# A change to a kernel

A Trainium2 kernel in raw Bass. Each change is traced through the code before it is run; then its result is given, and at the end why.

## The inputs

From the reference program:

~~~python
D_MODEL = 1024
BATCH = 1
SEQ = 128
DEPTH = 1
DEC_BATCH = 1
DEC_SEQ = 512
PAST_LEN = 128
GRID_W = 64
EPS = 1e-6
POOL_WIDTH = 256
POOL_GROUPS = 4
POOL_WINDOWS = (2, 4, 8, 16)
HYENA_WIDTH = 256
HYENA_BANDS = 16
HYENA_EMB = 1 + 2 * HYENA_BANDS
HYENA_FFN = 64
SCONV_WIDTH = 256
NA_HEADS = 8
NA_HEAD_DIM = 64
NA_WIDTH = NA_HEADS * NA_HEAD_DIM
NA_ROWS = 8
NA_COLS = 16
QBLK_COLS = 16
KBLK_COLS = 32
CTX_QBLK = 128
N_BRANCH = 4
IN_WIDTH = POOL_WIDTH + 3 * HYENA_WIDTH + 3 * SCONV_WIDTH + 3 * NA_WIDTH
MOE_GROUPS = 4
MOE_EXPERTS_PER_GROUP = 8
MOE_TOP_K = 2
MOE_D_FF = 256
kernel_name = 'hybrid_dit_step'
~~~

The reference program's inputs, by name, type and shape:

~~~text
x_prompt: float32 [1, 128, 1024]
x_sample: float32 [1, 512, 1024]
cache_k: float32 [1, 1, 128, 8, 64]
cache_v: float32 [1, 1, 128, 8, 64]
c: float32 [1, 1024]
c_ctx: float32 [1024]
w_ada: float32 [1, 1024, 6144]
b_ada: float32 [1, 6144]
norm_mix: float32 [1, 1024]
w_in: float32 [1, 1024, 3328]
w_gate: float32 [1, 1024, 4096]
b_gate: float32 [1, 4096]
pool_w: float32 [1, 4, 64, 64]
pool_scale: float32 [1, 256]
hyena_conv: float32 [1, 3, 768]
hyena_f1: float32 [1, 33, 64]
hyena_fb1: float32 [1, 64]
hyena_f2: float32 [1, 64, 64]
hyena_fb2: float32 [1, 64]
hyena_f3: float32 [1, 64, 256]
hyena_freq: float32 [1, 64]
hyena_decay: float32 [1, 256]
hyena_bias: float32 [1, 256]
sconv_w: float32 [1, 3, 256]
na_rpb: float32 [1, 8, 15, 31]
w_br_a: float32 [1, 256, 1024]
w_br_b: float32 [1, 256, 1024]
w_br_c: float32 [1, 256, 1024]
w_br_d: float32 [1, 512, 1024]
w_out: float32 [1, 1024, 1024]
norm_ffn: float32 [1, 1024]
w_route_group: float32 [1, 1024, 4]
b_route_group: float32 [1, 4]
w_route_exp: float32 [1, 4, 1024, 8]
b_route_exp: float32 [1, 4, 8]
w_e_gate: float32 [1, 4, 8, 1024, 256]
w_e_up: float32 [1, 4, 8, 1024, 256]
w_e_down: float32 [1, 4, 8, 256, 1024]
norm_final: float32 [1024]
~~~

## The kernel

This version passes the check below. Parts that the changes do not touch are left out, as marked.

~~~python
from contextlib import ExitStack
import numpy as np
import concourse.bass as bass
from concourse import mybir
F32 = mybir.dt.float32
U32 = mybir.dt.uint32
I32 = mybir.dt.int32
ALU = mybir.AluOpType
ACT = mybir.ActivationFunctionType
AX = mybir.AxisListType
P = 128
D = 1024
KD = D // P
TC, TL = 128, 512
T = TC + TL
NT = T // P
GRID_W = 64
HEADS, HD = 8, 64
NG, NE, FF = 4, 8, 256
EXPERTS = NG * NE
# ... lines 21 to 26 left out
WPAD = LPAD + TL + PAD
NBL, NBC = 3 * TL // 4, 3 * TC // 4
# ... lines 29 to 35 left out
CHUNK = [[(64, 128, 1), (0, 64, 4)], [(0, 128, 1), (128, 128, 2)], [(0, 128, 2), (128, 128, 3)],
         [(0, 128, 3), (128, 64, 5)]]
CAP = 64
HD2 = D // 2
BLOCKS = -(-T // CAP)
# ... lines 41 to 47 stand in the diff
    RANKS += _narrow[3 * _i:3 * _i + 3] + [FIXED + _i]
RANKS += _narrow[3 * (WIDE - FIXED):]
# ... lines 50 to 55 stand in the diff
V_CHUNKS = (11, 12)
CHUNK_OF = {at // P + i: c for c, at in enumerate(CHUNKS) if c < 11 for i in range(2)}
SLOT = {t: n % 8 for n, t in enumerate([2, 3, 4, 5, 6, 7, 8, 9, 10, 11, 12, 13, 0, 1])}
BRANCHES = [(0, 0, 2), (2, 2, 2), (1, 1, 2), (3, 3, 4)]
# ... lines 60 to 66 left out
CB = layout([("ident", P), ("ones", P), ("before", P), ("negdist", NT), ("gid", NG),
             ("eid", NE), ("slot0", EXPERTS), ("pair", 2 * NT), ("invwin", 2), ("edge", 2 * 4 * PAD),
             ("eps", 1), ("thr", BLOCKS - 1), ("blk", 2 * (BLOCKS - 1)), ("iota", NOV), ("half", 1), ("half_", 1), ("place", 2 * CAP), ("key", EXPERTS),
             ("keycol", 1), ("ranks", EXPERTS), ("fold", 2)])
CV = layout([("b_ada", 48), ("norm_mix", 8), ("b_gate", 32), ("norm_ffn", 8), ("pool_scale", 2),
             ("hyena_bias", 2), ("hyena_conv", 18), ("sconv_w", 6), ("fb1", 1), ("fb2", 1), ("freq", 1)])
def constants():
    f = np.float32
    blob = np.zeros((P, CB["_"][1]), f)
    def put(name, v):
        blob[:v.shape[0], CB[name][0]:CB[name][1]] = v
    i = np.arange(P)
    put("ident", np.eye(P))
    put("ones", np.ones((P, P)))
    put("before", i[:, None] < i[None, :])
# ... lines 82 to 85 left out
    put("slot0", np.tile(np.arange(EXPERTS) * float(LIST), (P, 1)))
    put("pair", np.stack([s * T + t * P + i for s in range(2) for t in range(NT)], 1))
# ... lines 88 to 90 left out
    for s, L in enumerate((TC, TL)):
        for side in range(2):
            t = np.arange(PAD) + side * (L - PAD)
            w = win[:, :, None]
            cnt = np.clip(t - w // 2 + w, 0, L) - np.clip(t - w // 2, 0, L)
# ... lines 96 to 101 left out
    put("iota", np.tile(np.arange(NOV), (P, 1)))
# ... lines 103 to 109 left out
    put("ranks", np.tile(np.array(RANKS, f), (P, 1)))
# ... lines 111 to 132 left out
    lists = np.full((EXPERTS, LIST), 2.0 * NPAIR, f)
# ... lines 134 to 141 left out
def make_steps():
# ... lines 143 to 171 left out
    for t in range(NT):
        s += [("out", t)]
        if t >= 1:
            s += [("hT", t - 1)]
# ... lines 176 to 182 stand in the diff
assert len(AT) == len(STEPS)
def loads_of(step):
    k = step[0]
    if k == "ada":
# ... lines 187 to 202 left out
RING, HELD = 4, 2
SLOTF = 2048
# ... lines 205 to 221 left out
def build(nc, I, O):
    with ExitStack() as ctx:
        def sb(name, n, parts=P, dt=F32):
            return ctx.enter_context(nc.sbuf_tensor(name, [parts, n], dt))
        def sem(name):
            return ctx.enter_context(nc.semaphore(name))
# ... lines 228 to 237 left out
        RA = sb("hT_region", KD * T)
        RR = sb("ring_region", (RING + HELD) * SLOTF)
        RY = sb("mixer_region", 6 * T)
        RQ = sb("qkv_region", 12 * T)
        RP = sb("padded_region", 8 * WPAD)
        RD = sb("dft_region", 8 * NBL + 2 * NBC + 6 * TL + 2 * TC)
        RB = sb("bias_region", 1792)
        RH = sb("hyena_region", 8800)
        def c_(name, parts=P):
            return cb[0:parts, CB[name][0]:CB[name][1]]
# ... lines 248 to 304 left out
        junk = RY[:, 2 * D:3 * D]
# ... lines 306 to 308 left out
        wroute = RP[:, 0:KD * 36].rearrange("p (k n) -> p k n", k=KD)
        rbias = RP[:, 288:324]
        lg = RP[:, 324:504].rearrange("p (t n) -> p t n", t=NT)
        b0 = 504
        def take(n):
            nonlocal b0
            b0 += n
            return RP[:, b0 - n:b0]
        m32 = take(160).rearrange("p (t g e) -> p t g e", t=NT, g=NG)
        selA = take(160).rearrange("p (t g e) -> p t g e", t=NT, g=NG)
        selB = take(160).rearrange("p (t g e) -> p t g e", t=NT, g=NG)
# ... lines 320 to 323 left out
        slotf = take(10)
        rankf = take(10)
        fl5 = take(2 * (BLOCKS - 1))
        ovs = take(NOV * (BLOCKS - 1))
        ovr = take(2 * NOV + 1)
        ovi = sb("further_lists", 2 * NOV + 1)
        cnt = take(2)
        idx = [RB[:, EXPERTS * b:EXPERTS * (b + 1)] for b in range(2)]
        idxo = RB[:, 64:66]
        slotu = RB[:, 70:80]
        idsel = RB[:, 128:448].rearrange("p (n e) -> p n e", e=EXPERTS)
        ranked = RB[:, 448:608].rearrange("p (t e) -> p t e", e=EXPERTS)
        idxT = RB[0:EXPERTS, 1056:1312]
        perm = RB[0:EXPERTS, 736:768]
        keys = RB[0:EXPERTS, 768:800]
# ... lines 339 to 345 stand in the diff
        hid_d = nc.dram_tensor("h2_pairs", [NPAIR, D], F32, kind="Internal").ap()
        out_d = nc.dram_tensor("moe_pairs", [NPAIR, D], F32, kind="Internal").ap()
        rpb_d = nc.dram_tensor("rpb_by_column", [HEADS * RPB_R, QC, 2 * QC], F32, kind="Internal").ap()
        val_d = nc.dram_tensor("latent_values", [TL, HEADS * HD], F32, kind="Internal").ap()
        list_d = nc.dram_tensor("slot_lists", [EXPERTS * LIST, 1], F32, kind="Internal").ap()
        psum_full = [sem(f"psum_full{i}") for i in range(4)]
        psum_free = [sem(f"psum_free{i}") for i in range(4)]
        ring_full = [sem(f"ring_full{i}") for i in range(RING + HELD)]
# ... lines 354 to 361 stand in the diff
        bias_in = [sem(f"bias_in{i}") for i in range(2)]
        x_again, kv_out, y_out = sem("x_again"), sem("kv_out"), sem("y_out")
        dve_own, act_own, pool_own = sem("dve_own"), sem("act_own"), sem("pool_own")
        (vec_done, scT_done, ssq_done, rms_done, xn_done, mod1_done, modulated, ident_in, rows_cleared, sin_in, sin_out, env_done, filt_done,
         abs_done, conv_done, u_done, hs_done, ysp_done, ya_pooled, yb_done, yc_done, padded_read, bias_ready01,
         bias_ready, exp_in, exp_out, merged_add, orow_done, mod_done, x1_done, ssq2_done, rms2_done,
         h2a_done, h2_done, gexp_in, gexp_out, mask_done, slots_done, flags_done, sel_done, list_ready) = (
            sem(n) for n in ("vec_done", "scT_done", "ssq_done", "rms_done", "xn_done", "mod1_done", "modulated", "ident_in", "rows_cleared", "sin_in",
# ... lines 370 to 373 left out
                             "mask_done", "slots_done", "flags_done", "sel_done", "list_ready"))
        def ps(step):
            return pair_ps[AT[step] % 4]
        def computed(eng, step):
            eng.wait_ge(psum_full[AT[step] % 4], AT[step] // 4 + 1)
        def drained(eng, step):
            eng.wait_ge(psum_free[AT[step] % 4], AT[step] // 4 + 1)
        def frees(ins, step):
            ins.then_inc(psum_free[AT[step] % 4], 1)
# ... lines 383 to 386 left out
        class Own:
            def __init__(self, eng, s):
                self.eng, self.s, self.n = eng, s, 0
            def put(self, ins):
                self.n += 1
                ins.then_inc(self.s, 1)
            def wait(self):
                self.eng.wait_ge(self.s, self.n)
# ... lines 395 to 405 stand in the diff
        xg = [RY[:, HD2 * i:HD2 * (i + 1)] for i in range(BUFS)]
        sil, hid, hidT = ([RY[:, 2 * D + P * (2 * n + i):2 * D + P * (2 * n + i + 1)] for i in range(2)]
                          for n in range(3))
        xgT = [RP[:, 2 * D + HD2 * i:2 * D + HD2 * (i + 1)].rearrange("p (k h b) -> p k h b", k=4, h=2)
               for i in range(2)]
        yg = [RP[:, 3 * D + HD2 * i:3 * D + HD2 * (i + 1)] for i in range(BUFS)]
        w_full = [sem(f"expert_weights{i}") for i in range(SETS)]
        wd_full = [sem(f"expert_second_weights{i}") for i in range(SETS)]
        xg_full = [sem(f"gathered{i}") for i in range(BUFS)]
        y_sent = [sem(f"scattered{i}") for i in range(BUFS)]
        xT_full, xT_free, gu_full, gu_free, dn_full, dn_free, sil_done, ht_full, ht_free, ids_ready = (
            sem(n) for n in ("moe_x_turned", "moe_x_drained", "moe_up_full", "moe_up_free", "moe_down_full",
# ... lines 418 to 423 stand in the diff
        fin_d = [RR[:, 2 * D * i:2 * D * (i + 1)].rearrange("p (s d) -> p s d", s=2) for i in range(NT)]
        fin_in = [sem(f"pair_rows_in{t}") for t in range(NT)]
        fin_first, fin_sum, fin_g2, fin_sq, fin_rms, fin_done = (
            sem(f"final_{n}") for n in ("first", "sum", "g2", "x2", "rms", "done"))
        block = ctx.enter_context(nc.Block())
        def n_further(eng):
            eng.wait_ge(list_ready, 1)
            return eng.value_load(ovi[0:1, 2 * NOV:2 * NOV + 1].bitcast(I32), min_val=0, max_val=NOV)
        @block.sync
        def _(sp):
            w_in, w_gate, w_out, w_ada = I["w_in"][0], I["w_gate"][0], I["w_out"][0], I["w_ada"][0]
            sp.dma_start(cb[:, 0:P], I["blob"][:, 0:P]).then_inc(ident_in, 16)
            sp.dma_start(cb[:, P:], I["blob"][:, P:]).then_inc(blob_in, 16)
            sp.dma_start(xrow[:, 0, :], I["x_prompt"][0]).then_inc(x_in, 16)
            sp.dma_start(xrow[:, 1:NT, :], I["x_sample"][0].rearrange("(t p) d -> p t d", p=P)).then_inc(x_in, 16)
            for name, _ in LOADS:
                at_slot, _, reader = PLACE[name]
                if reader:
                    computed(sp, reader)
                slot, landed = ring[at_slot], ring_full[at_slot]
                if name[0] in ("branch", "wout"):
                    src = w_out if name[0] == "wout" else [I["w_br_a"], I["w_br_c"], I["w_br_b"], I["w_br_d"]][name[1]][0]
                    at = 2 * P * name[-1]
                    sp.dma_start(slot.rearrange("p (k n) -> p k n", k=2),
                                 src[at:at + 2 * P, :].rearrange("(k p) n -> p k n", p=P)
                                 ).then_inc(landed, 16)
                else:
                    if name[0] == "ada":
                        src, at = w_ada, 512 * name[1] + CW_ * name[2]
                    elif name[0] == "win":
                        src, at = w_in, CHUNKS[name[1]]
                    else:
                        src, at = w_gate, D * BRANCHES[name[1]][1] + CW_ * name[2]
                    sp.dma_start(slot.rearrange("p (k n) -> p k n", k=KD),
                                 src[:, at:at + CW_].rearrange("(k p) n -> p k n", p=P)
                                 ).then_inc(landed, 16)
                if name == ("branch", 3, 1):
                    computed(sp, ("O", 4 * NT - 1))
                    sp.wait_ge(kv_out, 32)
                    sp.dma_start(x1[:, 0, :], I["x_prompt"][0]).then_inc(x_again, 16)
                    sp.dma_start(x1[:, 1:NT, :], I["x_sample"][0].rearrange("(t p) d -> p t d", p=P)
# ... lines 465 to 467 left out
            wd = I["w_e_down"].rearrange("l g e (k p) n -> (l g e) p k n", p=P)
            def load_one(dst, src, e, done):
                sp.dma_start(dst, src[e] if isinstance(e, int) else
                             src[bass.ds(e, 1)].rearrange("a p k n -> (a p) k n")).then_inc(done, 16)
            def load_up(e, s, done):
# ... lines 473 to 493 stand in the diff
                    sp.wait_ge(dn_full, END[pos - 1 - SETS] + 1)
# ... lines 495 to 501 stand in the diff
                with sp.Fori(0, n) as i:
                    sp.wait_ge(dn_full, NBLK + i)
                    e = sp.value_load(ovi[0:1, bass.ds(i, 1)].bitcast(I32), min_val=0, max_val=EXPERTS - 1)
                    load_up(e, 0, ov_w)
                    load_down(e, 0, ov_w)
            sp.wait_ge(scatters_done, 1)
            for t in range(NT):
                for s in range(2):
                    sp.dma_start(fin_d[t][:, s, :], out_d[s * T + t * P:s * T + (t + 1) * P, :]
                                 ).then_inc(fin_in[t], 16)
            for t in range(NT):
                sp.wait_ge(fin_done, t + 1)
                dst = O[0][0] if t == 0 else O[1][0][(t - 1) * P:t * P, :]
                sp.dma_start(dst, x1[:, t, :]).then_inc(y_out, 16)
            sp.wait_ge(y_out, 16 * NT)
            sp.wait_ge(kv_out, 32)
        @block.gpsimd
        def _(pool):
# ... lines 520 to 523 left out
            for name, src in (("b_ada", I["b_ada"][0].rearrange("(r c) -> r c", c=P)),
# ... lines 525 to 532 left out
                pool.dma_start(vrows[0][a:b, :], src).then_inc(vecs_in, 16)
# ... lines 534 to 546 left out
            pool.dma_start(RD[:, :], I["dft"]).then_inc(dft_in, 16)
            pool.dma_start(list_d.rearrange("(e t) a -> e (t a)", e=EXPERTS), I["lists"]).then_inc(list_init, 16)
# ... lines 549 to 554 left out
            def load_bias(h, done):
                for r in range(GR):
                    at = h * RPB_R + RPB_R // 2 - r
                    pool.dma_start(raw[h][QC * r:QC * (r + 1), :].rearrange("p (k c) -> p k c", k=GR),
                                   rpb_d[at:at + GR].rearrange("k q c -> q k c")).then_inc(done, 16)
# ... lines 560 to 606 left out
            def mod_rows():
                computed(pool, ("O", 4 * NT - 1))
                drained(pool, ("rows",))
                pool.dma_start(rows_d, junk[0:64, 0:P]).then_inc(rows_out, 16)
                pool.wait_ge(rows_out, 16)
                rv = rows_d.rearrange("(i k) c -> i (k c)", k=KD)
                for i in range(8):
                    pool.dma_start(rowb[:, i, :], rv[i].partition_broadcast(P)).then_inc(rows_in, 16)
# ... lines 615 to 630 left out
            for t in range(NT):
                k = 0 if t == 0 else 1
                pool.wait_ge(h2a_done, t + 1)
                if t == 0:
                    pool.wait_ge(rows_in, 128)
# ... lines 636 to 646 left out
            def gather(b, idx_ap):
                pool.indirect_dma_start(xg[b], None, hid_rows, bass.IndirectOffsetOnAxis(ap=idx_ap, axis=0),
                                        bounds_check=2 * NPAIR - 1, oob_is_err=False).then_inc(xg_full[b], 16)
            def scatter(b, idx_ap):
                pool.indirect_dma_start(out_rows, bass.IndirectOffsetOnAxis(ap=idx_ap, axis=0), yg[b], None,
                                        bounds_check=2 * NPAIR - 1, oob_is_err=False).then_inc(y_sent[b], 16)
            def rows_of(n):
                pos, b = BLOCK[n]
                return idx[b].bitcast(U32)[:, pos:pos + 1]
            drained(pool, ("perm",))
            pool.wait_ge(h2_out[0], 32 * 3)
# ... lines 658 to 674 stand in the diff
            n = n_further(pool)
            for u in range(BUFS):
                pool.wait_ge(y_sent[u], 16 * USES[u])
            pool.wait_ge(xg_full[0], 16 * USES[0])
            with pool.If(n > 0):
                with pool.Fori(0, n) as i:
                    at = pool.value_load(ovi[0:1, bass.ds(i + NOV, 1)].bitcast(I32), min_val=0,
                                         max_val=EXPERTS * LIST - CAP)
                    for h in range(2):
                        pool.dma_start(idxo[CAP * h:CAP * (h + 1), 0:1], list_d[bass.ds(at, CAP), :]
# ... lines 685 to 687 left out
                    gather(0, idxo[:, 1:2].bitcast(U32))
                    pool.wait_ge(dn_free, i + (NBLK + 1))
                    step_over()
                    scatter(0, idxo[:, 1:2].bitcast(U32))
                    pool.wait_ge(y_sent[0], i * 16 + 16 * (USES[0] + 1))
            pool.sem_inc(scatters_done, 1)
# ... lines 694 to 698 left out
        def _(act):
# ... lines 700 to 702 left out
            def squares():
                act.wait_ge(x_in, 32)
                for t in range(NT):
                    own.put(act.activation(RA[:, D * t:D * (t + 1)], xrow[:, t, :], ACT.Square,
                                           accum_out=ssq[:, t:t + 1]))
                own.wait()
                act.activation(rms, ssq, ACT.Sqrt, bias=c_("eps"), scale=1.0 / D).then_inc(rms_done, 1)
# ... lines 710 to 737 left out
            for st in STEPS:
# ... lines 739 to 816 left out
                elif k == "OT":
                    computed(act, st)
                    n = st[1]
                    frees(act.activation(qT[:, n // NT, P * (n % NT):P * (n % NT + 1)], ps(st)[:, 0:P], ACT.Copy), st)
                elif k == "gate":
# ... lines 822 to 829 left out
                    frees(act.activation(gate[:, n % 2, :], ps(st)[:, W0:1024], ACT.Sigmoid,
                                         bias=v_("b_gate")[:, KD * g + dj:KD * g + dj + 1]), st)
                elif k == "out":
# ... lines 833 to 835 left out
                    act.activation(rms[:, t:t + 1], ssq[:, t:t + 1], ACT.Sqrt, bias=c_("eps"), scale=1.0 / D
                                   ).then_inc(ssq2_done, 1)
                elif k == "hT":
                    t = st[1]
                    computed(act, st)
                    frees(act.activation(hT[:, :, P * t:P * (t + 1)],
                                         ps(st)[:, :].rearrange("p (k t) -> p k t", k=KD), ACT.Copy), st)
                elif k == "pos":
# ... lines 844 to 846 left out
            def turned(n, u):
                act.wait_ge(xT_full, n + 1)
                if not isinstance(n, int) or n >= 2:
                    act.wait_ge(gu_full, n - 1)
                act.activation(xgT[u].rearrange("p k h b -> p (k h b)"), MX[u], ACT.Copy).then_inc(xT_free, 1)
            def silu(n, u):
                act.wait_ge(gu_full, n + 1)
# ... lines 854 to 860 stand in the diff
                if n + 1 < NBLK:
                    turned(n + 1, (n + 1) % 2)
            n = n_further(act)
            with act.If(n > 0):
                with act.Fori(0, n) as i:
                    turned(i + NBLK, 0)
                    silu(i + NBLK, 0)
            for n in range(NT + 2):
# ... lines 869 to 872 left out
                if n >= 2:
# ... lines 874 to 876 left out
                    act.activation(rms[:, t:t + 1], ssq[:, t:t + 1], ACT.Sqrt, bias=c_("eps"), scale=1.0 / D
                                   ).then_inc(fin_rms, 1)
        @block.vector
        def _(dve):
            own = Own(dve, dve_own)
            link, put = own.link, own.put
            ts, tt, stt = dve.tensor_scalar, dve.tensor_tensor, dve.scalar_tensor_tensor
            dve.memset(RD[:, 0:1024], 0.0).then_inc(rows_cleared, 1)
            put(dve.memset(RP[:, :], 0.0))
            def normalise():
                dve.wait_ge(rms_done, 1)
                link(dve.reciprocal(rstd, rms))
                for t in range(NT):
                    ts(xrow[:, t, :], xrow[:, t, :], rstd[:, t:t + 1], None, ALU.mult).then_inc(xn_done, 1)
            def conv3(dst, src, w):
                n = WPAD - 2 * PAD
                link(ts(dst[:, PAD:PAD + n], src[:, PAD - 1:PAD - 1 + n], w[0], None, ALU.mult))
                link(stt(dst[:, PAD:PAD + n], src[:, PAD:PAD + n], w[1], dst[:, PAD:PAD + n], ALU.mult, ALU.add))
# ... lines 895 to 898 left out
            def sine_argument(n, st):
# ... lines 900 to 915 left out
                ts(x, x, lim, -lim, ALU.min, ALU.max).then_inc(sin_in, 1)
# ... lines 917 to 938 left out
            def pool_mixer(j):
# ... lines 940 to 944 left out
                half = slice(64, P)
# ... lines 946 to 1038 left out
            def sum_half(c, h):
# ... lines 1040 to 1054 left out
                dve.sem_inc(ada_summed, 1)
# ... lines 1056 to 1072 left out
            for st in STEPS:
# ... lines 1074 to 1076 left out
                elif k == "f3":
# ... lines 1078 to 1085 left out
                    stt(env[:, ts_:ts_ + n, :], f, -1.0, f, ALU.mult, ALU.max).then_inc(abs_done, 1)
# ... lines 1087 to 1136 left out
                elif k == "rows":
# ... lines 1138 to 1146 left out
                    dve.sem_inc(mod_done, 1)
                    computed(dve, st)
                    frees(dve.tensor_copy(junk[0:64, 0:P], ps(st)[0:64, 0:P]), st)
                elif k == "out":
# ... lines 1151 to 1153 left out
                    if t == 0:
                        dve.wait_ge(rows_in, 128)
                        dve.wait_ge(x_again, 32)
                        dve.wait_ge(rows_out, 16)
# ... lines 1158 to 1174 left out
                elif k == "count":
# ... lines 1176 to 1178 left out
                    def first_max(vals, top, n, ids, scratch, out):
                        link(dve.tensor_reduce(top, vals, AX.X, ALU.max))
                        link(tt(out, vals, top.unsqueeze(2).to_broadcast([P, NT, n]), ALU.is_equal))
                        idb = ids.unsqueeze(1).to_broadcast([P, NT, n])
                        link(tt(scratch, out, idb, ALU.mult))
                        link(dve.tensor_reduce(r5[11], scratch, AX.X, ALU.min))
                        link(tt(out, r5[11].unsqueeze(2).to_broadcast([P, NT, n]), idb, ALU.is_equal))
                    first_max(gl, r5[0], NG, c_("gid"), gx[0], gx[2])
                    link(tt(gx[0], gl, r5[0].unsqueeze(2).to_broadcast([P, NT, NG]), ALU.subtract))
                    for t in range(NT):
                        put(tt(m32[:, t], el[:, t], gx[2][:, t, :].unsqueeze(2).to_broadcast([P, NG, NE]), ALU.mult))
# ... lines 1190 to 1193 left out
                    first_max(ex[0], r5[1], NE, c_("eid"), ex[4], ex[1])
                    link(stt(ex[3], ex[1], -3e38, ex[0], ALU.mult, ALU.add))
                    first_max(ex[3], r5[2], NE, c_("eid"), ex[4], ex[2])
                    tt(r5[3], r5[2], r5[1], ALU.subtract).then_inc(gexp_in, 1)
                    for t in range(NT):
                        g = gx[2][:, t, :].unsqueeze(2).to_broadcast([P, NG, NE])
                        put(tt(selA[:, t], ex[1][:, t, :].unsqueeze(1).to_broadcast([P, NG, NE]), g, ALU.mult))
                        put(tt(selB[:, t], ex[2][:, t, :].unsqueeze(1).to_broadcast([P, NG, NE]), g, ALU.mult))
# ... lines 1202 to 1204 left out
                    link(tt(m32.rearrange(flat), selA.rearrange(flat), selB.rearrange(flat), ALU.add))
# ... lines 1206 to 1209 left out
                    tt(cum[:, 5], cum[:, 4], m[:, 4], ALU.add).then_inc(mask_done, 1)
                    dve.wait_ge(gexp_out, 1)
                    link(dve.tensor_reduce(r5[5], gx[1], AX.X, ALU.add))
                    link(ts(r5[6], r5[4], 1.0, None, ALU.add))
# ... lines 1214 to 1225 stand in the diff
                    put(stt(keys, ps(st)[0:32, 32:64], float(EXPERTS), c_("key", 32), ALU.mult, ALU.add))
                    frees(tt(fl5[0:32, 0:nb], ps(st)[0:32, 0:1].to_broadcast([32, nb]), c_("thr", 32), ALU.is_gt), st)
# ... lines 1228 to 1236 stand in the diff
                    for s, sel in enumerate((selA, selB)):
                        sel3 = sel.rearrange("p t g e -> p t (g e)")
                        link(tt(ranked, sel3, posb, ALU.mult))
                        link(dve.tensor_reduce(rankf[:, NT * s:NT * (s + 1)], ranked, AX.X, ALU.add))
                    for n in range(2 * NT):
                        put(ts(atplace[:, n, :], c_("place"), rankf[:, n:n + 1], None, ALU.is_equal))
                    own.wait()
                    dve.sem_inc(places_done, 1)
                    drained(dve, ("count",))
                    link(tt(fl5[0:32, 0:1], fl5[0:32, 0:1], narrow, ALU.mult))
                    dve.tensor_reduce(cnt[0:32, 0:1], fl5[0:32, 0:BLOCKS - 1], AX.X, ALU.add).then_inc(flags_done, 1)
                elif k == "blocks":
                    computed(dve, st)
                    for b in range(2):
                        ins = dve.tensor_copy(idxT[:, P * b:P * (b + 1)].rearrange("e (h j) -> e h j", h=2),
                                              ps(st)[0:EXPERTS, CAP * b:CAP * (b + 1)].unsqueeze(1)
                                              .to_broadcast([EXPERTS, 2, CAP]))
                        if b == 0:
                            put(ins)
                    own.wait()
# ... lines 1257 to 1263 stand in the diff
                        if b == 0:
# ... lines 1265 to 1294 stand in the diff
                    dve.wait_ge(ht_full, n - 1)
                tt(hid[u], MG[u][:, P:2 * P], sil[u], ALU.mult).then_inc(gu_free, 1)
            def hidden_turned(n, u):
                dve.wait_ge(ht_full, n + 1)
                if not isinstance(n, int) or n >= 2:
                    dve.wait_ge(dn_full, n - 1)
                dve.tensor_copy(hidT[u], MH[u][:, 0:P]).then_inc(ht_free, 1)
            def result(n, b, u, sent):
                dve.wait_ge(dn_full, n + 1)
                if not isinstance(sent, int) or sent:
                    dve.wait_ge(y_sent[b], sent)
                dve.tensor_copy(yg[b], MD[u]).then_inc(dn_free, 1)
            for n in range(NBLK):
                hidden(n, n % 2)
# ... lines 1309 to 1314 stand in the diff
                with dve.Fori(0, n) as i:
                    dve.wait_ge(ov_idx_in, i * 32 + 32)
                    ts(idxo[:, 1:2].bitcast(U32), idxo[:, 0:1], 2.0, c_("half_"), ALU.mult, ALU.add
                       ).then_inc(ov_idx_ready, 1)
                    hidden(i + NBLK, 0)
                    hidden_turned(i + NBLK, 0)
                    result(i + NBLK, 0, 0, i * 16 + 16 * USES[0])
            dve.wait_ge(nfin_in, 16)
            for n in range(NT + 2):
                if n < NT:
                    a, b = fin_d[n][:, 0, :], fin_d[n][:, 1, :]
                    dve.wait_ge(fin_first, n + 1)
                    stt(a, b, wB[:, n:n + 1], a, ALU.mult, ALU.add).then_inc(fin_sum, 1)
# ... lines 1328 to 1331 left out
                if n >= 2:
# ... lines 1333 to 1335 left out
                    stt(x1[:, t, :], x1[:, t, :], rstd[:, t:t + 1], fin_n, ALU.mult, ALU.mult).then_inc(fin_done, 1)
        @block.tensor
        def _(pe):
            mm = pe.matmul
            def wide(ps_, lhsT, rhs, start, stop, m=P):
                mm(ps_[0:m, W0:W0 + TC], lhsT, rhs[:, 0:TC], start=start, stop=stop)
                return mm(ps_[0:m, W0 + TC:1024], lhsT, rhs[:, TC:T], start=start, stop=stop)
# ... lines 1343 to 1354 left out
            for n, st in enumerate(STEPS):
# ... lines 1356 to 1499 left out
                elif k == "br":
# ... lines 1501 to 1511 left out
                    for i in range(kb):
                        if i % 2 == 0:
                            w = loaded(pe, ("branch", b, i // 2)).rearrange("p (k n) -> p k n", k=2)
                        src = (yaT, ycT, ybT, qT)[b][:, min(i, 1) if b < 3 else i, :]
# ... lines 1516 to 1518 left out
                        else:
                            mm(p_[:, W0:W0 + TC], w[:, i % 2, at], src[:, 0:TC], start=(i == 0), stop=(i == kb - 1))
                            ins = mm(p_[:, W0 + TC:1024], w[:, i % 2, at],
                                     src[:, TC:T].rearrange("p (n r c) -> p r n c", n=4, r=GR), start=(i == 0),
# ... lines 1523 to 1526 left out
                elif k == "out":
# ... lines 1528 to 1530 left out
                    for kt in range(KD):
                        if kt % 2 == 0:
                            w = loaded(pe, ("wout", kt // 2)).rearrange("p (k n) -> p k n", k=2)
                        for half in range(2):
                            ins = mm(p_[:, 512 * half:512 * (half + 1)], merged[:, kt, P * t:P * (t + 1)],
                                     w[:, kt % 2, 512 * half:512 * (half + 1)], start=(kt == 0), stop=(kt == KD - 1))
# ... lines 1537 to 1541 left out
                elif k == "route":
# ... lines 1543 to 1545 left out
                    for kt in range(KD):
                        ins = mm(p_[:, 0:36], hT[:, kt, P * t:P * (t + 1)], wroute[:, kt, :], start=(kt == 0),
                                 stop=(kt == KD - 1))
                elif k == "count":
                    pe.wait_ge(mask_done, 1)
                    mm(p_[0:EXPERTS, 0:1], cum[:, 5], c_("ones")[:, 0:1], start=True, stop=True)
                    ins = mm(p_[0:EXPERTS, 32:64], c_("ones")[:, 0:EXPERTS], cum[:, 5], start=True, stop=True)
                elif k == "pos":
# ... lines 1554 to 1559 stand in the diff
                        ins = mm(p_[0:EXPERTS, 0:2 * CAP], idsel[:, i, :], atplace[:, i, :], start=(i == 0),
# ... lines 1561 to 1587 stand in the diff
                    pe.wait_ge(xT_free, drained_x)
                for kt in range(4):
                    ins = turn(MX[u][:, P * kt:P * (kt + 1)], xg[b].rearrange("r (p k) -> r k p", k=4)[:, kt, :])
                ins.then_inc(xT_full, 1)
            def up(n, u, s, arrived, weights, freed):
                pe.wait_ge(arrived, weights)
                pe.wait_ge(xT_free, n + 1)
                if not isinstance(freed, int) or freed > 0:
                    pe.wait_ge(gu_free, freed)
                for kt in range(KD):
                    for f in range(2):
                        ins = mm(MG[u][CAP * f:CAP * (f + 1), 0:2 * P], xgT[u][:, kt % 4, kt // 4, :],
                                 wsets[s][1][:, kt, :, P * f:P * (f + 1)], start=(kt == 0), stop=(kt == KD - 1))
                ins.then_inc(gu_full, 1)
            def turn_hidden(n, u, freed):
                pe.wait_ge(gu_free, n + 1)
                if not isinstance(freed, int) or freed > 0:
                    pe.wait_ge(ht_free, freed)
                turn(MH[u][:, 0:P], hid[u]).then_inc(ht_full, 1)
            def down(n, u, s, arrived, weights, freed):
                pe.wait_ge(arrived, weights)
                pe.wait_ge(ht_free, n + 1)
                if not isinstance(freed, int) or freed > 0:
                    pe.wait_ge(dn_free, freed)
# ... lines 1612 to 1622 stand in the diff
                if n + 1 < NBLK:
                    turn_x(n + 1, (n + 1) % BUFS, (n + 1) % 2, 16 * ((n + 1) // BUFS + 1), n)
# ... lines 1625 to 1638 stand in the diff
        "hyena_freq", "hyena_decay", "hyena_bias", "sconv_w", "w_br_a", "w_br_b", "w_br_c", "w_br_d", "w_out",
        "norm_ffn", "w_route_group", "b_route_group", "w_route_exp", "b_route_exp", "w_e_gate", "w_e_up", "w_e_down",
        "norm_final"]
_OUTS = [(1, TC, D), (1, TL, D), (1, 1, TC, HEADS, HD), (1, 1, TC, HEADS, HD)]
def kernel(**inputs):
# ... lines 1644 to 1656 left out
    outs = [nc.dram_tensor(f"out_{i}", shape, F32, kind="ExternalOutput").ap() for i, shape in enumerate(_OUTS)]
# ... lines 1658 to 1660 left out
~~~

## The check

Each version is built for the chip and then run in the instruction-level simulator with its race detector on. The run must end, and the outputs must be finite and agree with the reference within bounds. A version can fail by a data race, a semaphore race, a deadlock, NaN or inf, wrong values, a read of memory that it has not written, or a refusal by the build. The simulator fills memory that was never written with NaN and refuses most reads of bytes that still belong to an earlier tile.

## Change 1, to the kernel above

~~~diff
--- before.py
+++ after.py
@@ -41,7 +41,7 @@
 LIST = BLOCKS * CAP
 NPAIR = 2 * T
 NOV = 20
-FIXED, WIDE = 4, 10
+FIXED, WIDE = 2, 8
 _narrow = list(range(WIDE, EXPERTS))
 RANKS = list(range(FIXED))
 for _i in range(WIDE - FIXED):
@@ -50,6 +50,7 @@
 BLOCK = [(pos, b) for pos, rank in enumerate(RANKS) for b in range(2 if rank < WIDE else 1)]
 NBLK = len(BLOCK)
 END = {pos: n for n, (pos, b) in enumerate(BLOCK)}
+LATE = 4
 W0 = 384
 CW_ = 256
 CHUNKS = [256, 512, 768, 1024, 1280, 1536, 0, 1792, 2048, 2304, 2560, 2816, 3072]
@@ -176,7 +177,7 @@
         if t >= 2:
             s += [("route", t - 2)]
     s += [("hT", NT - 1), ("route", NT - 2), ("route", NT - 1)]
-    s += [("count",), ("pos",), ("blocks",), ("perm",), ("further",), ("lists",)]
+    s += [("count",), ("pos",), ("ids",), ("blocks",), ("perm",)]
     return s
 STEPS = make_steps()
 AT = {s: n for n, s in enumerate(STEPS)}
@@ -339,7 +340,7 @@
         kcol, rank, narrow = RB[0:EXPERTS, 800:801], RB[0:EXPERTS, 801:802], RB[0:EXPERTS, 802:803]
         expert_ids = RB[0:1, 832:864]
         cum = RB[:, 864:1056].rearrange("p (t e) -> p t e", e=EXPERTS)
-        atplace = RH[:, 3 * D:3 * D + 2 * NT * 2 * CAP].rearrange("p (n j) -> p n j", j=2 * CAP)
+        atplace = RP[:, 3 * D:3 * D + 2 * NT * 2 * CAP].rearrange("p (n j) -> p n j", j=2 * CAP)
         fin_n = RH[:, 2 * D:3 * D]
         pair_ps = [ctx.enter_context(nc.psum_tensor(f"pair{i}", [P, 1024], F32)) for i in range(4)]
         rows_d = nc.dram_tensor("mod_rows", [64, P], F32, kind="Internal").ap()
@@ -354,8 +355,8 @@
         blob_in, vecs_in, x_in, filt_in, dft_in, cache_in, bias01_in, pw_in, route_in, nfin_in = (
             sem(n) for n in ("blob_in", "vecs_in", "x_in", "filt_in", "dft_in", "cache_in", "bias01_in",
                              "pw_in", "route_in", "nfin_in"))
-        rows_out, rows_in, list_init, list_out, places_done = (
-            sem(n) for n in ("rows_out", "rows_in", "list_init", "list_out", "places_done"))
+        rows_out, rows_in, list_init, list_out, places_done, perm_done = (
+            sem(n) for n in ("rows_out", "rows_in", "list_init", "list_out", "places_done", "perm_done"))
         rpb_out, cond_in, ada_summed = sem("rpb_out"), sem("cond_in"), sem("modulation_summed")
         win_in, val_out, val_in = sem("window_in"), sem("values_out"), sem("values_in")
         h2_out = [sem(f"h2_out{i}") for i in range(2)]
@@ -395,11 +396,12 @@
             def link(self, ins):
                 self.put(ins)
                 self.wait()
-        wsets = [(RR[:, 0:4096], RR[:, 4096:6144]), (RR[:, 6144:10240], RR[:, 10240:12288]),
-                 (RA[:, 0:4096], RD[:, 0:2048]), (RD[:, 2048:6144], RH[:, 6144:8192])]
+        wsets = [(RR[:, 0:4096], RR[:, 4096:5120], RR[:, 5120:6144]),
+                 (RR[:, 6144:10240], RR[:, 10240:11264], RR[:, 11264:12288]),
+                 (RA[:, 0:4096], RD[:, 0:D], RD[:, D:2 * D]), (RD[:, 2048:6144], RQ[:, 0:D], RQ[:, D:2 * D]),
+                 (RH[:, 4096:8192], RA[:, 4096:5120], RY[:, 2816:3840])]
         wsets = [(ab.rearrange("p (g h x) -> p g h x", g=2, h=2),
-                  ab.rearrange("p (g k f) -> p k g f", g=2, k=KD),
-                  c.rearrange("p (k n) -> p k n", k=2)) for ab, c in wsets]
+                  ab.rearrange("p (g k f) -> p k g f", g=2, k=KD), c) for ab, *c in wsets]
         SETS = len(wsets)
         BUFS = 4
         USES = [len(range(u, NBLK, BUFS)) for u in range(BUFS)]
@@ -418,6 +420,8 @@
                              "moe_down_free", "moe_silu_done", "moe_hidden_turned", "moe_hidden_drained",
                              "expert_ids_ready"))
         scatters_done, pool_steps = sem("scatters_done"), sem("pool_steps")
+        flags_counted, further_turned = sem("further_counted"), sem("further_listed")
+        FX = pair_ps[2][:, 2 * P:3 * P]
         ov_idx_in, ov_idx_ready = sem("further_idx_in"), sem("further_idx_ready")
         ov_w = sem("further_weights")
         MX, MG, MH, MD = ([pair_ps[n][:, HD2 * i:HD2 * (i + 1)] for i in range(2)] for n in range(4))
@@ -473,21 +477,25 @@
                 load_one(wsets[s][0][:, 0], wg, e, done)
                 load_one(wsets[s][0][:, 1], wu, e, done)
             def load_down(e, s, done):
-                load_one(wsets[s][2], wd, e, done)
+                for f in range(2):
+                    src = wd[e][:, f, :] if isinstance(e, int) else wd[bass.ds(e, 1)].rearrange("a p k n -> (a p) k n")[:, f, :]
+                    sp.dma_start(wsets[s][2][f], src).then_inc(done, 16)
             def load_expert(e, s):
                 load_up(e, s, w_full[s])
                 load_down(e, s, wd_full[s])
             computed(sp, ("out", NT - 1))
-            load_expert(0, 0)
-            load_expert(1, 1)
+            for pos in range(FIXED):
+                load_expert(pos, pos)
             computed(sp, ("route", NT - 1))
-            load_expert(2, 2)
             sp.wait_ge(h2_done, NT)
-            load_expert(3, 3)
+            def expert_at(pos):
+                return sp.value_load(expert_ids[0:1, pos:pos + 1].bitcast(I32), min_val=0, max_val=EXPERTS - 1)
             sp.wait_ge(ids_ready, 1)
+            for pos in range(FIXED, SETS):
+                load_expert(expert_at(pos), pos)
             before = None
             for pos in range(SETS, EXPERTS):
-                e = sp.value_load(expert_ids[0:1, pos:pos + 1].bitcast(I32), min_val=0, max_val=EXPERTS - 1)
+                e = expert_at(pos)
                 sp.wait_ge(gu_full, END[pos - SETS] + 1)
                 load_up(e, pos % SETS, w_full[pos % SETS])
                 if pos > SETS:
@@ -495,7 +503,7 @@
                     load_down(before, (pos - 1) % SETS, wd_full[(pos - 1) % SETS])
                 before = e
             sp.wait_ge(dn_full, END[EXPERTS - 1 - SETS] + 1)
-            load_down(before, SETS - 1, wd_full[SETS - 1])
+            load_down(before, (EXPERTS - 1) % SETS, wd_full[(EXPERTS - 1) % SETS])
             n = n_further(sp)
             sp.wait_ge(dn_full, NBLK)
             with sp.If(n > 0):
@@ -658,17 +666,20 @@
             pool.wait_ge(h2_out[1], 32 * 2)
             for n in range(BUFS):
                 gather(n, rows_of(n))
-            pool.wait_ge(slots_done, 1)
-            pool.wait_ge(list_init, 16)
-            for n in range(2 * NT):
-                pool.indirect_dma_start(list_d, bass.IndirectOffsetOnAxis(ap=slotu[:, n:n + 1].bitcast(U32), axis=0),
-                                        c_("pair")[:, n:n + 1], None).then_inc(list_out, 16)
             for n in range(NBLK):
                 if n + BUFS < NBLK:
                     pool.wait_ge(xT_full, n + 1)
                     gather(n % BUFS, rows_of(n + BUFS))
                 pool.wait_ge(dn_free, n + 1)
                 scatter(n % BUFS, rows_of(n))
+                if n == LATE:
+                    pool.wait_ge(slots_done, 1)
+                    pool.wait_ge(list_init, 16)
+                for i in range(2 * (n - LATE), 2 * (n - LATE) + 2):
+                    if 0 <= i < 2 * NT:
+                        pool.indirect_dma_start(
+                            list_d, bass.IndirectOffsetOnAxis(ap=slotu[:, i:i + 1].bitcast(U32), axis=0),
+                            c_("pair")[:, i:i + 1], None).then_inc(list_out, 16)
             def step_over():
                 pool.sem_inc(pool_steps, 1)
             pool.wait_ge(list_out, 32 * NT)
@@ -854,7 +865,6 @@
                 if not isinstance(n, int) or n >= 2:
                     act.wait_ge(gu_free, n - 1)
                 act.activation(sil[u], MG[u][:, 0:P], ACT.Silu).then_inc(sil_done, 1)
-            act.wait_ge(slots_done, 1)
             turned(0, 0)
             for n in range(NBLK):
                 silu(n, n % 2)
@@ -1214,12 +1224,6 @@
                     link(tt(r5[7], r5[5], r5[6], ALU.mult))
                     link(dve.reciprocal(wA, r5[7]))
                     put(tt(wB, wA, r5[4], ALU.mult))
-                    for s, sel in enumerate((selA, selB)):
-                        ids = c_("pair")[:, NT * s:NT * (s + 1)].unsqueeze(2).to_broadcast([P, NT, EXPERTS])
-                        to = idsel[:, NT * s:NT * (s + 1), :]
-                        sel3 = sel.rearrange("p t g e -> p t (g e)")
-                        link(ts(to, ids, -2.0 * NPAIR, None, ALU.add))
-                        put(tt(to, to, sel3, ALU.mult))
                     computed(dve, st)
                     nb = BLOCKS - 1
                     put(stt(kcol, ps(st)[0:32, 0:1], float(EXPERTS), c_("keycol", 32), ALU.mult, ALU.add))
@@ -1228,9 +1232,19 @@
                     own.wait()
                     link(ts(keys, keys, kcol, None, ALU.is_gt))
                     link(dve.tensor_reduce(rank, keys, AX.X, ALU.add))
-                    put(ts(perm, c_("ranks", 32), rank, None, ALU.is_equal))
+                    ts(perm, c_("ranks", 32), rank, None, ALU.is_equal).then_inc(perm_done, 1)
                     put(ts(narrow, rank, WIDE - 0.5, None, ALU.is_gt))
+                    for s, sel in enumerate((selA, selB)):
+                        ids = c_("pair")[:, NT * s:NT * (s + 1)].unsqueeze(2).to_broadcast([P, NT, EXPERTS])
+                        to = idsel[:, NT * s:NT * (s + 1), :]
+                        sel3 = sel.rearrange("p t g e -> p t (g e)")
+                        link(ts(to, ids, -2.0 * NPAIR, None, ALU.add))
+                        put(tt(to, to, sel3, ALU.mult))
                 elif k == "pos":
+                    computed(dve, ("ids",))
+                    frees(dve.tensor_copy(expert_ids.bitcast(I32), ps(("ids",))[0:1, 0:EXPERTS]), ("ids",))
+                    drained(dve, ("ids",))
+                    dve.sem_inc(ids_ready, 1)
                     computed(dve, st)
                     frees(dve.tensor_copy(posb, ps(st)[:, 0:160].rearrange("p (t n) -> p t n", t=NT)), st)
                     drained(dve, st)
@@ -1257,7 +1271,6 @@
                     frees(ins, st)
                 elif k == "perm":
                     computed(dve, st)
-                    put(dve.tensor_copy(expert_ids.bitcast(I32), ps(st)[0:1, 512:512 + EXPERTS]))
                     for b in range(2):
                         ins = ts(idx[b].bitcast(U32), ps(st)[:, EXPERTS * b:EXPERTS * (b + 1)], 2.0, c_("half"),
                                  ALU.mult, ALU.add)
@@ -1265,30 +1278,27 @@
                             put(ins)
                     own.wait()
                     frees(ins, st)
-                    drained(dve, st)
-                    dve.sem_inc(ids_ready, 1)
-                elif k == "further":
-                    computed(dve, st)
-                    nb = BLOCKS - 1
-                    link(stt(cnt[0:32, 1:2], ps(st)[0:32, 0:1], -1.0, narrow, ALU.add, ALU.add))
-                    frees(dve.tensor_copy(ovr[0:1, 2 * NOV:2 * NOV + 1], ps(st)[0:1, 8:9]), st)
-                    for b in range(nb):
-                        link(ts(ovs[0:32, NOV * b:NOV * (b + 1)], c_("iota", 32), float(b), cnt[0:32, 1:2],
-                                ALU.subtract, ALU.is_equal))
-                        ts(ovs[0:32, NOV * b:NOV * (b + 1)], ovs[0:32, NOV * b:NOV * (b + 1)], fl5[0:32, b:b + 1],
-                           None, ALU.mult).then_inc(sel_done, 1)
-                elif k == "lists":
-                    computed(dve, st)
-                    frees(dve.tensor_copy(ovr[0:1, 0:2 * NOV], ps(st)[0:1, 0:2 * NOV]), st)
-                    drained(dve, st)
-                    drained(dve, ("further",))
-                    dve.tensor_copy(ovi[0:1, :].bitcast(I32), ovr[0:1, :]).then_inc(list_ready, 1)
-                    for s, sel in enumerate((selA, selB)):
-                        sel3 = sel.rearrange("p t g e -> p t (g e)")
-                        link(tt(ranked, sel3, c_("slot0").unsqueeze(1).to_broadcast([P, NT, EXPERTS]), ALU.mult))
-                        link(dve.tensor_reduce(slotf[:, NT * s:NT * (s + 1)], ranked, AX.X, ALU.add))
-                    link(tt(slotf, slotf, rankf, ALU.add))
-                    dve.tensor_copy(slotu.bitcast(U32), slotf).then_inc(slots_done, 1)
+            def count_further():
+                dve.wait_ge(flags_counted, 1)
+                nb = BLOCKS - 1
+                link(stt(cnt[0:32, 1:2], FX[0:32, 0:1], -1.0, narrow, ALU.add, ALU.add))
+                put(dve.tensor_copy(ovr[0:1, 2 * NOV:2 * NOV + 1], FX[0:1, 8:9]))
+                for b in range(nb):
+                    link(ts(ovs[0:32, NOV * b:NOV * (b + 1)], c_("iota", 32), float(b), cnt[0:32, 1:2],
+                            ALU.subtract, ALU.is_equal))
+                    ts(ovs[0:32, NOV * b:NOV * (b + 1)], ovs[0:32, NOV * b:NOV * (b + 1)], fl5[0:32, b:b + 1],
+                       None, ALU.mult).then_inc(sel_done, 1)
+            def list_further():
+                dve.wait_ge(further_turned, 1)
+                link(dve.tensor_copy(ovr[0:1, 0:2 * NOV], FX[0:1, 16:16 + 2 * NOV]))
+                dve.tensor_copy(ovi[0:1, :].bitcast(I32), ovr[0:1, :]).then_inc(list_ready, 1)
+            def pair_slots():
+                for s, sel in enumerate((selA, selB)):
+                    sel3 = sel.rearrange("p t g e -> p t (g e)")
+                    link(tt(ranked, sel3, c_("slot0").unsqueeze(1).to_broadcast([P, NT, EXPERTS]), ALU.mult))
+                    link(dve.tensor_reduce(slotf[:, NT * s:NT * (s + 1)], ranked, AX.X, ALU.add))
+                link(tt(slotf, slotf, rankf, ALU.add))
+                dve.tensor_copy(slotu.bitcast(U32), slotf).then_inc(slots_done, 1)
             def hidden(n, u):
                 dve.wait_ge(sil_done, n + 1)
                 if not isinstance(n, int) or n >= 2:
@@ -1309,6 +1319,12 @@
                 if n:
                     result(n - 1, (n - 1) % BUFS, (n - 1) % 2, 16 * ((n - 1) // BUFS))
                 hidden_turned(n, n % 2)
+                if n == LATE - 3:
+                    count_further()
+                elif n == LATE - 2:
+                    list_further()
+                elif n == LATE - 1:
+                    pair_slots()
             result(NBLK - 1, (NBLK - 1) % BUFS, (NBLK - 1) % 2, 16 * ((NBLK - 1) // BUFS))
             n = n_further(dve)
             with dve.If(n > 0):
@@ -1554,6 +1570,10 @@
                     mm(p_[:, 0:160], c_("before"), m32.rearrange("p t g e -> p (t g e)"), start=True, stop=False)
                     ins = mm(p_[:, 32:160], c_("ones"), cum[:, 1:NT].rearrange("p t e -> p (t e)"), start=False,
                              stop=True)
+                elif k == "ids":
+                    pe.wait_ge(perm_done, 1)
+                    ins = mm(p_[0:1, 0:EXPERTS], c_("blk", 32).rearrange("p (b i) -> p b i", i=2)[:, 0, 0:1], perm,
+                             start=True, stop=True)
                 elif k == "blocks":
                     pe.wait_ge(places_done, 1)
                     for i in range(2 * NT):
@@ -1561,27 +1581,26 @@
                                  stop=(i == 2 * NT - 1))
                 elif k == "perm":
                     drained(pe, ("blocks",))
-                    mm(p_[0:1, 512:512 + EXPERTS], c_("blk", 32).rearrange("p (b i) -> p b i", i=2)[:, 0, 0:1], perm,
-                       start=True, stop=True)
                     for b in range(2):
                         ins = mm(p_[:, EXPERTS * b:EXPERTS * (b + 1)],
                                  idxT[:, P * b:P * (b + 1)], perm,
                                  start=True, stop=True)
-                elif k == "further":
-                    pe.wait_ge(flags_done, 1)
-                    mm(p_[0:32, 0:1], c_("before")[0:32, 0:32], cnt[0:32, 0:1], start=True, stop=True)
-                    ins = mm(p_[0:1, 8:9], cnt[0:32, 0:1], c_("ones")[0:32, 0:1], start=True, stop=True)
-                elif k == "lists":
-                    nb = BLOCKS - 1
-                    pe.wait_ge(sel_done, nb)
-                    ids = c_("blk", 32).rearrange("p (b i) -> p b i", i=2)
-                    for i in range(2):
-                        for b in range(nb):
-                            ins = mm(p_[0:1, NOV * i:NOV * (i + 1)], ids[:, b, i:i + 1],
-                                     ovs[0:32, NOV * b:NOV * (b + 1)], start=(b == 0), stop=(b == nb - 1))
                 ins.then_inc(psum_full[n % 4], 1)
             for st in STEPS[-4:]:
                 drained(pe, st)
+            def count_further():
+                pe.wait_ge(flags_done, 1)
+                mm(FX[0:32, 0:1], c_("before")[0:32, 0:32], cnt[0:32, 0:1], start=True, stop=True)
+                mm(FX[0:1, 8:9], cnt[0:32, 0:1], c_("ones")[0:32, 0:1], start=True, stop=True).then_inc(flags_counted, 1)
+            def list_further():
+                nb = BLOCKS - 1
+                pe.wait_ge(sel_done, nb)
+                ids = c_("blk", 32).rearrange("p (b i) -> p b i", i=2)
+                for i in range(2):
+                    for b in range(nb):
+                        ins = mm(FX[0:1, 16 + NOV * i:16 + NOV * (i + 1)], ids[:, b, i:i + 1],
+                                 ovs[0:32, NOV * b:NOV * (b + 1)], start=(b == 0), stop=(b == nb - 1))
+                ins.then_inc(further_turned, 1)
             def turn_x(n, b, u, arrivals, drained_x):
                 pe.wait_ge(xg_full[b], arrivals)
                 if not isinstance(drained_x, int) or drained_x > 0:
@@ -1612,11 +1631,11 @@
                 for f in range(2):
                     for half in range(2):
                         ins = mm(MD[u][CAP * half:CAP * (half + 1), :], hidT[u][:, CAP * f:CAP * (f + 1)],
-                                 wsets[s][2][:, f, HD2 * half:HD2 * (half + 1)], start=(f == 0), stop=(f == 1))
+                                 wsets[s][2][f][:, HD2 * half:HD2 * (half + 1)], start=(f == 0), stop=(f == 1))
                 ins.then_inc(dn_full, 1)
             def down_of(n):
                 pos = BLOCK[n][0]
-                down(n, n % 2, pos % SETS, wd_full[pos % SETS], 16 * (pos // SETS + 1), n - 1)
+                down(n, n % 2, pos % SETS, wd_full[pos % SETS], 32 * (pos // SETS + 1), n - 1)
             turn_x(0, 0, 0, 16, 0)
             for n, (pos, b) in enumerate(BLOCK):
                 up(n, n % 2, pos % SETS, w_full[pos % SETS], 32 * (pos // SETS + 1), n - 1)
@@ -1625,14 +1644,18 @@
                 if n:
                     down_of(n - 1)
                 turn_hidden(n, n % 2, n - 1)
+                if n == LATE - 3:
+                    count_further()
+                elif n == LATE - 2:
+                    list_further()
             down_of(NBLK - 1)
             n = n_further(pe)
             with pe.If(n > 0):
                 with pe.Fori(0, n) as i:
                     turn_x(i + NBLK, 0, 0, i * 16 + 16 * (USES[0] + 1), i + NBLK)
-                    up(i + NBLK, 0, 0, ov_w, i * 48 + 48, i + NBLK)
+                    up(i + NBLK, 0, 0, ov_w, i * 64 + 64, i + NBLK)
                     turn_hidden(i + NBLK, 0, i + NBLK)
-                    down(i + NBLK, 0, 0, ov_w, i * 48 + 48, i + NBLK)
+                    down(i + NBLK, 0, 0, ov_w, i * 64 + 64, i + NBLK)
     return nc
 _INS = ["x_prompt", "x_sample", "cache_k", "cache_v", "c", "c_ctx", "w_ada", "b_ada", "norm_mix", "w_in", "w_gate",
         "b_gate", "pool_w", "pool_scale", "hyena_conv", "hyena_f1", "hyena_fb1", "hyena_f2", "hyena_fb2", "hyena_f3",
~~~

### Trace

1. The diff, in order.
- `FIXED, WIDE` go from 4, 10 to 2, 8; `LATE = 4`.
- The step tail becomes count, pos, ids, blocks, perm.
- `atplace` moves from RH to RP at 3072.
- The semaphores `perm_done`, `flags_counted` and `further_turned` are new.
- `wsets` has five sets, with the down weights in two halves.
- `FX = pair_ps[2][:, 2 * P:3 * P]` is new.
- The sync queue loads two fixed experts, then `expert_at(pos)`; down loads are two DMAs.
- Pool moves the list scatters into the block loop.
- ACT loses `act.wait_ge(slots_done, 1)`.
- DVE moves `idsel` after `perm`, drains `ids` in `pos`, and runs `count_further`, `list_further` and `pair_slots` at n = 1, 2, 3.
- PE gains `ids`, runs the first two helpers at n = 1, 2, and has thresholds 32 and 64.

2. Does the block table still add up? `_narrow` has 24 entries. Six trips use 18 of them and add ranks 2 to 7; the remainder is 6. That gives 2 + 24 + 6 = 32 positions, and NBLK = 32 + 8 = 40. The `key` table lines are left out. The table closes.

3. Do the weight counts agree? `load_up` gives 32 per expert. `load_down` now gives 2 x 16 = 32, and `down_of` waits for `32 * (pos // SETS + 1)`. A further expert gives 64 on `ov_w`, and both waits say `i * 64 + 64`. Positions 0 to 4 fill sets 0 to 4. Position 5 reuses set 0 after `gu_full` reaches `END[0] + 1`, and its down half waits for `dn_full`. The last load is position 31, set 1, after `END[26] + 1`. Counts close.

4. Do the new weight slots overlap live tiles? RY[2816:3840] starts where `hidT` ends (2048 + 6 x 128 = 2816) and ends at 6T = 3840. RA[4096:5120] ends at KD*T = 5120. RH[4096:8192] no longer meets `atplace`, and `fin_n` is RH[2048:3072]. RQ[0:2048] holds the attention data; sync has waited for `("out", NT - 1)` and for `h2_done`. Any alias among the left-out lines cannot be settled. `atplace` spans RP 3072 to 4352, shared with `yg`. `result(0)` writes `yg` only after down(0), which follows the blocks and perm matmuls on PE. No fault here.

5. Is the `ids` step well ordered? PE waits for `perm_done`, raised by the instruction that writes `perm`, and multiplies. DVE in `pos` waits for `computed(("ids",))`, copies, waits for its drain and raises `ids_ready`. PE issues pos before ids and neither needs the other drained, so no cycle arises. `idsel` is finished before `places_done`, since the `own.wait()` before that increment covers its puts. `STEPS[-4:]` is pos, ids, blocks, perm, covering all four PSUM pairs before the MoE stage.

6. Can Pool stall? At n = 4 it waits for `slots_done`, raised by DVE's `pair_slots` at n = 3. Before that it waits for `dn_free` 5, which DVE gives at its n = 5, so slots come first. The scatters use i = 0,1 at n = 4 through 8,9 at n = 8: ten DMAs, 160 = 32 * NT. This closes. The removed ACT wait guarded the start of `turned(0, 0)`, which writes RP 2048 to 3072 only; the later slot work uses `rankf`, `slotf` (the `take` area) and RB. Part of the `take` area is left out; the printed part stays well below 2048.

7. Now FX. `pair_ps[2]` is [P, 1024] fp32, two 2 KiB banks of 512 columns. `MH[0]` is columns 0:512 and `MH[1]` is 512:1024; FX is columns 256:384, so it shares the bank of `MH[0]` though no bytes. The question is whether PE touches this bank while DVE does.

8. At n = 1 PE runs `down_of(0)`, which waits for `ht_free` 1, so `hidden_turned(0)` has read MH[0]. `turn_hidden(1)` writes MH[1], the other bank. `count_further` then writes FX[0:32, 0:1] and FX[0:1, 8:9]. DVE waits for `flags_counted` before reading. PE's next write to this bank is `turn_hidden(2)`, which waits for `gu_free` 3, given by DVE's `hidden(2)`. That stands after DVE's `count_further`, whose links waited for both FX reads. The n = 1 trip is clean.

9. At n = 2, u = 0. PE runs `turn(MH[u][:, 0:P], hid[u]).then_inc(ht_full, 1)`, into columns 0:128 of the bank, with `ht_full` = 3. Next it runs `list_further`. Its only wait is `pe.wait_ge(sel_done, nb)`. With T = 640 and CAP = 64, BLOCKS = 10 and nb = 9. The nine increments come from DVE's `count_further` at n = 1, before DVE's `hidden(2)`, so the wait is already met. PE then issues 2 x 9 = 18 matmuls into FX[0:1, 16:56], in the same bank.

10. Meanwhile DVE at n = 2 runs `hidden(2)`, `result(1)` and `hidden_turned(2)`. The last waits for `ht_full` 3 and `dn_full` 1, then executes `dve.tensor_copy(hidT[u], MH[u][:, 0:P])` over all 128 partitions. `ht_full` 3 is raised before the 18 matmuls, so nothing holds the copy until they end. In the other direction, PE does not wait for `ht_free` 3 until `down_of(2)` in trip n = 3, after `list_further`. So the DVE read and the PE writes are unordered in one bank, and partition 0 lies in both accesses. The Trainium skill's PSUM page states that a TensorE write and a VectorE read of one bank and quadrant at once is a collision, disjoint columns included, and that the hardware does not stall.

11. Could DVE's earlier work separate them in time? `result(1)` starts on `dn_full` 2, before `turn_hidden(2)`, and may take part of the matmul time. That is only timing; no semaphore orders the pair. DVE's `list_further` itself waits for `further_turned`, and PE's next write to this bank is `turn_hidden(4)`, after `gu_free` 5. Those accesses close.

12. Forecast: counts, loads and scatters hold up where printed. The fault met is at block 2: PE's `list_further` writes into FX while DVE may be reading MH[0] in the same bank. It rests on the race detector judging PSUM by bank rather than by byte, or on the timing overlapping. A PSUM bank conflict is the likeliest outcome.

Verdict before the run: it fails with a data race (chance of passing: 27 in 100).

### Result

The version failed with a data race.

~~~text
PsumBankConflict: PSUM bank conflict (core 0): DVE READ(pair2) and the earlier PE WRITE(pair2) both use PSUM bank 4, partitions 0-31, and nothing orders them: the earlier instruction is PE instruction #1941 and engine DVE is only synchronized with PE instructions through #1928.
Prior Instruction I-7211 :  PE Matmult out=[dt.float32@pair2_set+292:[[1024, 1], [1, 20]]] in=[dt.float32@padded_region_set+1562:[[5312, 32], [1, 20]], dt.float32@constants_set+526:[[754, 32], [1, 1]]] start_tensor_calc=False stop_tensor_calc=False tile_size=(32, 32) tile_position=(0, 0) 
Current Instruction I-4198 : DVE TensorCopy wait:S[moe_down_full]>=1 out=[dt.float32@mixer_region_set+2560:[[3840, 128], [1, 128]]] in=[dt.float32@pair2_set:[[1024, 128], [1, 128]]]  update:S[moe_hidden_drained]++1
~~~

## Trying a fix

Step 10 found it: bank 4 holds both `MH[0]`, read by the TensorCopy that raises `moe_hidden_drained`, and PE's FX column 36 (`pair2_set+292`). PE must wait for `ht_free` 3 before `list_further`'s matmuls; earlier, `turn_hidden(2)` would not have run.

~~~diff
--- before.py
+++ after.py
@@ -1596,4 +1596,5 @@
                 nb = BLOCKS - 1
                 pe.wait_ge(sel_done, nb)
+                pe.wait_ge(ht_free, LATE - 1)
                 ids = c_("blk", 32).rearrange("p (b i) -> p b i", i=2)
                 for i in range(2):
~~~

`hidden_turned(2)` raises `ht_free` to 3 = `LATE - 1` once its read of `MH[0]` is done, so the matmuls follow it. It needs only `ht_full` 3, `dn_full` 2 and `gu_free` work that PE has already issued, so no cycle arises. `ht_free` 4 needs `turn_hidden(3)`, after this wait, so the count is unambiguous. The remaining risk is a later fault hidden so far, in the five-set weight rotation or the delayed scatters. Chance of passing: 84 in 100.

The patched version passed the check.

The pass confirms that ordering the list matmuls after the copy removes the reported conflict; the patched version was not run on a chip. It cures the fault and gives up the overlap of those matmuls with `hidden_turned(2)`. "needs only `ht_full` 3" is false: `hidden(2)` also waits for `sil_done` 3, and DVE, not PE, raises `gu_free`. Still no cycle, for `turn_hidden(2)` has waited for `gu_free` 3. No further printed place needs mending.

## Why change 1 failed

The deciding rule, in the check's message and on the page of the Trainium skill titled "PSUM — Partial Sum Buffer", goes by bank and quadrant, not by byte.

Before the change the same matmuls were steps of their own, and `for st in STEPS[-4:]` drained them before the block stage began.

On a chip. The page measures PSUM_COLLISION and wrong reads for a TensorE write against a VectorE read, disjoint columns included; a chip would be harmed if the two overlap (not run).

The trace in hindsight. Step 10 decided it, on step 9's order.

Two slips. Step 7 says that FX shares no bytes with `MH[0]`, but `MH[0]` as defined is columns 0:512 and contains FX; only the columns in use, `MH[0][:, 0:P]`, are disjoint from it. In step 6: "`turned(0, 0)`, which writes RP 2048 to 3072 only"; `xgT[0]` is RP 2048 to 2560, and 3072 is the end of both buffers. Neither slip changes a conclusion.

Step 12 left open whether PSUM is judged by bank or by byte; the message settles it: by bank and partitions. Step 8's finding that `count_further` is clean in `MH[0]`'s bank agrees with the patched version, which keeps it there. Step 4 left aliases in left-out lines open, and step 6 rested partly on an unprinted part of the `take` area; the patched version leaves both unchanged and passes the simulator.

To carry over. When scratch output is put into unused columns of a PSUM bank that another engine reads or writes, check that a semaphore orders every such access in the same quadrant against the new matmuls, including accesses released by an increment issued just before them.
